# A change to a kernel

A Trainium2 kernel in raw Bass. Each change is traced through the code before it is run; then its result is given, and at the end why.

## The inputs

From the reference program:

~~~python
D_MODEL = 2048
BATCH = 1
SEQ = 256
DEPTH = 2
CHUNK = 64
NORM_EPS = 1e-6
NEG_INF = -1e30
A_HEADS = 16
A_KV_HEADS = 4
A_GROUP = A_HEADS // A_KV_HEADS
A_HEAD_DIM = 64
A_WINDOW = 128
A_WIN_CHUNKS = A_WINDOW // CHUNK
A_BAND = A_WIN_CHUNKS * CHUNK
REL_BUCKETS = 32
REL_MAX_DIST = 128
B_HEADS = 8
B_KEY_DIM = 128
B_VAL_DIM = 128
B_CONV = 4
LRU_WIDTH = D_MODEL
LRU_BLOCKS = 8
LRU_BLOCK_W = LRU_WIDTH // LRU_BLOCKS
LRU_C = 8.0
LRU_CONV = 4
D_FF = 4 * D_MODEL
N_EVEN = (DEPTH + 1) // 2
N_ODD = DEPTH // 2
A_Q = A_HEADS * A_HEAD_DIM
A_KV = A_KV_HEADS * A_HEAD_DIM
B_QK = B_HEADS * B_KEY_DIM
B_V = B_HEADS * B_VAL_DIM
B_CONV_CH = 2 * B_QK + B_V
EVEN_SPLITS = (A_Q, A_KV, A_KV, B_CONV_CH, B_V, B_HEADS, B_HEADS)
EVEN_IN = sum(EVEN_SPLITS)
EVEN_MIX = A_Q + B_V
kernel_name = 'hybrid_swa_gdn_rglru_block'
~~~

The reference program's inputs, by name, type and shape:

~~~text
x: float32 [1, 256, 2048]
norm_g: float32 [2, 4, 2048]
w_in_even: float32 [1, 2048, 5648]
w_out_even: float32 [1, 2048, 2048]
attn_sinks: float32 [1, 16]
rel_bias: float32 [32, 16]
gdn_conv_w: float32 [1, 4, 3072]
gdn_a_log: float32 [1, 8]
gdn_dt_bias: float32 [1, 8]
gdn_norm_g: float32 [1, 128]
w_in_odd: float32 [1, 2048, 4096]
w_out_odd: float32 [1, 2048, 2048]
rec_conv_w: float32 [1, 4, 2048]
rec_conv_b: float32 [1, 2048]
lru_gate_w: float32 [1, 2, 8, 256, 256]
lru_gate_b: float32 [1, 2, 2048]
lru_lambda: float32 [1, 2048]
w_up: float32 [2, 2048, 8192]
w_down: float32 [2, 8192, 2048]
~~~

## The kernel

This version passes the check below. Parts that the changes do not touch are left out, as marked.

~~~python
from contextlib import ExitStack
import concourse.bass as bass
from concourse import mybir
import numpy as np
ALU = mybir.AluOpType
ACT = mybir.ActivationFunctionType
AXX = mybir.AxisListType.X
F32 = mybir.dt.float32
F32R = mybir.dt.float32r
P = 128
T = 256
D = 2048
KT = D // P
EPS = 1e-6
NEG = -1e30
HEADS_A, KV_HEADS, DH = 16, 4, 64
HEADS_B = 8
C = 128
NCH = T // C
HG = 4
FF = 4 * D
LRU_C = 8.0
PAIR = 2
BW = 512
SLOTS = 4
BT = BW // P
EVEN_QKV, EVEN_GATE, EVEN_ATT = 6, 2, 3
PP_IN = D // (P * PAIR)
MLP_PARTS = 2
HT = FF // P // MLP_PARTS
UP_BLOCKS = HT // BT
PP_DOWN = HT // PAIR
MLP_PAIRS = MLP_PARTS * (UP_BLOCKS * PP_IN + (D // BW) * PP_DOWN)
PAIRS_EVEN_IN = (EVEN_QKV + EVEN_GATE + EVEN_ATT) * PP_IN
PAIRS_OUT = (D // BW) * PP_IN
PAIRS_ODD = 4 * PP_IN + 4 * (2 + PP_IN)
TOTAL_PAIRS = PAIRS_EVEN_IN + PAIRS_OUT + MLP_PAIRS + PAIRS_ODD + PAIRS_OUT + MLP_PAIRS
COL_G = 0
COL_CONVB = COL_G + 8 * KT
COL_GN = COL_CONVB + 4 * 24
COL_RCW = COL_GN + 1
COL_RCB = COL_RCW + 4 * KT
COL_GB = COL_RCB + KT
COL_LAM = COL_GB + 2 * KT
NCOLS = COL_LAM + KT
REL = 384
LEVELS = 7
K_ID, K_ONES, K_TRI = 0, P, 2 * P
K_LEV = 3 * P
NCONST = K_LEV + LEVELS * P
def t5_onehot():
    rel = np.arange(REL) - (T - 1)
    n = np.abs(rel)
    large = 8 + (np.log(np.maximum(n, 1).astype(np.float32) / np.float32(8)) / np.float32(np.log(16.0))
                 * np.float32(8)).astype(np.int32)
    b = np.where(rel > 0, 16, 0) + np.where(n < 8, n, np.minimum(large, 15))
    return (np.arange(32)[:, None] == b[None, :]).astype(np.float32)
def shape_constants():
    i = np.arange(P)
    c = np.zeros((P, NCONST), np.float32)
    c[:, K_ID:K_ID + P] = np.eye(P)
    c[:, K_ONES:K_ONES + P] = 1.0
    c[:, K_TRI:K_TRI + P] = i[:, None] <= i[None, :]
    for l in range(LEVELS):
        s = 1 << l
        j, q = i[:, None], i[None, :]
        c[:, K_LEV + l * P:K_LEV + (l + 1) * P] = (q // s == j // s + 1) & (q // (2 * s) == j // (2 * s))
    return c
def trunk(nc, x_d, stream_d, ba_d, cols_d, rows_d, rel_bias_d, const_d, onehot_d, out_d):
    bias_rows_d = nc.dram_tensor("bias_rows", (P, HEADS_A, REL), F32).ap()
    with ExitStack() as ctx:
        def sb(name, shape, dt=F32, where=ctx):
            return where.enter_context(nc.sbuf_tensor(name, shape, dt))
        sems = {}
        def S(name):
            if name not in sems:
                sems[name] = ctx.enter_context(nc.semaphore(name))
            return sems[name]
        ps = ctx.enter_context(nc.psum_tensor("ps", [P, 8, 512], F32))
        raw = sb("raw", [P, SLOTS, PAIR * BW])
        wH = sb("wH", [P, SLOTS, PAIR, BW], F32R)
        wL = sb("wL", [P, SLOTS, PAIR, BW], F32R)
# ... lines 83 to 88 left out
        r_post = sb("r_post", [P, T])
        ssq = sb("ssq", [P, BT, T])
        sq = sb("sq", [P, BT, T])
        ident, ones, tri = (con[:, k:k + P] for k in (K_ID, K_ONES, K_TRI))
        def g_col(layer, which, k):
            c0 = COL_G + (layer * 4 + which) * KT
            return cols[:, c0 + k:c0 + k + 1]
        eps_col = sb("eps_col", [P, 1])[:, 0:1]
        even = ExitStack()
# ... lines 98 to 105 left out
        with ExitStack() as tmp:
# ... lines 107 to 114 left out
            X = sb("X", [P, NCH, HG, C], where=tmp)
            XT = sb("XT", [P, NCH, HG, C], where=tmp)
# ... lines 117 to 120 left out
        MT = kb[:, :, :].rearrange("p h (c t) -> p c h t", c=NCH)
# ... lines 122 to 143 left out
            lc = sb("lc", [P, 8, KT], where=tmp)
# ... lines 145 to 147 left out
            ev = sb("ev", [P, BT, T], where=tmp)
        def MT4(c, h):
            return kb[:, :, :].rearrange("p h (c t) -> p (h c) t", c=NCH)[:, HG * c + h]
        UPS = {"up00": 0, "up01": 1, "up10": 2, "up11": 3}
        SECOND = {"down01": 0, "down11": 1}
        block = ctx.enter_context(nc.Block())
        starts, pair0, block0 = {}, 0, 0
        for name, blocks, pairs in (("even_in", 11, PAIRS_EVEN_IN), ("even_out", 4, PAIRS_OUT),
                                    ("up00", UP_BLOCKS, UP_BLOCKS * PP_IN), ("down00", 4, 4 * PP_DOWN),
                                    ("up01", UP_BLOCKS, UP_BLOCKS * PP_IN), ("down01", 4, 4 * PP_DOWN),
                                    ("odd_x", 4, 4 * PP_IN), ("odd_g", 4, 4 * (2 + PP_IN)),
                                    ("odd_out", 4, PAIRS_OUT),
                                    ("up10", UP_BLOCKS, UP_BLOCKS * PP_IN), ("down10", 4, 4 * PP_DOWN),
# ... lines 161 to 166 left out
            def __init__(self, eng, sem):
                self.eng, self.sem, self.n = eng, sem, 0
            def link(self, ins):
                ins.then_inc(self.sem, 1)
                self.n = self.n + 1
                self.eng.wait_ge(self.sem, self.n)
        def fori(eng, chain, count, per, body):
            n0 = chain.n
            with eng.Fori(0, count) as i:
                chain.n = n0 + i * per
                body(i)
            made = chain.n - (n0 + i * per) if False else per
            chain.n = n0 + count * made
        def rep(ap, n):
            return ap.unsqueeze(len(ap.shape)).to_broadcast(list(ap.shape) + [n])
        def tokens(ap):
            return ap.unsqueeze(1).to_broadcast([P, BT, T])
        def tiles(buf, i, n=BT):
            return buf[:, n * i:n * i + n] if isinstance(i, int) else buf[:, bass.ds(n * i, n)]
        def one(buf, i):
            return buf[:, i] if isinstance(i, int) else buf[:, bass.ds(i, 1)].rearrange("p o t -> p (o t)")
        def col(i):
            return cols[:, i:i + 1] if isinstance(i, int) else cols[:, bass.ds(i, 1)]
        def chunked(ap):
            return ap.rearrange("p h (c t) -> p c h t", c=NCH)
        STATS = {"even_pre": 0, "even_post": 1, "mlp0_pre": 2, "mlp0_post": 3,
                 "odd_pre": 4, "odd_post": 5, "mlp1_pre": 6, "mlp1_post": 7}
        PRES = {"even": 0, "mlp0": 1, "odd": 2, "mlp1": 3}
        LAYER = {"even": 0, "mlp0": 0, "odd": 1, "mlp1": 1}
        WHICH = {"even": 0, "mlp0": 2, "odd": 0, "mlp1": 2}
        lam = cols[:, COL_LAM:COL_LAM + KT]
        @block.sync
        def _(sp):
            sp.dma_start(cols[:, :], cols_d).then_inc(S("cols_in"), 16)
            for i in range(SLOTS):
                sp.dma_start(x[:, 4 * i:4 * i + 4], x_d[:, 4 * i:4 * i + 4]).then_inc(S(f"x_in{i}"), 16)
                sp.dma_start(raw[:, i], stream_d[i]).then_inc(S(f"raw_in{i}"), 16)
            with sp.Fori(1, TOTAL_PAIRS // SLOTS) as q:
                for i in range(SLOTS):
                    sp.wait_ge(S("lo_ready"), SLOTS * (q - 1) + i + 1)
                    sp.dma_start(raw[:, i], stream_d[bass.ds(SLOTS * q + i, 1)].rearrange("o p n -> (o p) n")
                                 ).then_inc(S(f"raw_in{i}"), 16)
            for i in range(4):
                sp.wait_ge(S("x_ready"), 3 * KT + 4 * i + 4)
                sp.dma_start(out_d[:, 4 * i:4 * i + 4], x[:, 4 * i:4 * i + 4]).then_inc(S("out_stored"), 16)
            sp.wait_ge(S("out_stored"), 64)
        @block.gpsimd
        def _(pool):
            pool.dma_start(con[:, :], const_d).then_inc(S("con_in"), 16)
            pool.dma_start(ba_w[:, :, :], ba_d).then_inc(S("ba_in"), 16)
            def add_squares(name):
                m = STATS[name]
                for i in range(1, 4):
                    pool.wait_ge(S("squared"), 4 * m + i + 1)
                    if i > 1:
                        pool.wait_ge(S("squares_added"), 3 * m + i - 1)
                    nc.gpsimd.tensor_tensor(ssq[:, :, :], ssq[:, :, :], sq[:, :, :], ALU.add
                                            ).then_inc(S("squares_added"), 1)
            add_squares("even_pre")
            pool.wait_ge(S("even_in_done"), 1)
            pool.dma_start(rows[:, :], rows_d).then_inc(S("rows_in"), 16)
            for g in range(2):
                for l in range(LEVELS):
                    if l == 0:
                        pool.wait_ge(S("at_ready"), g + 1)
                    else:
                        pool.wait_ge(S("p_ready"), 2 * (LEVELS * g + l))
                    if l == 1:
                        pool.wait_ge(S("xt0_ready"), g + 1)
                    mask = con[:, K_LEV + l * P:K_LEV + (l + 1) * P].unsqueeze(1).to_broadcast([P, 2 * HG, C])
                    nc.gpsimd.tensor_tensor(kb[:, :, :].rearrange("p h (c t) -> p (h c) t", c=NCH),
                                            At[:, :, :, :].rearrange("p c h t -> p (c h) t"), mask, ALU.mult
                                            ).then_inc(S("mt_ready"), 1)
            pool.wait_ge(S("gdn_done"), 1)
            pool.dma_start(rows_a[:, :], rows_d).then_inc(S("rows_a_in"), 16)
            pool.dma_start(rel_sb[:, :], rel_bias_d).then_inc(S("rel_in"), 16)
            pool.dma_start(oh_sb[:, :], onehot_d).then_inc(S("rel_in"), 16)
            for j in range(2):
                pool.dma_start(ksw[DH * j:DH * j + DH, :, :], att[DH * (1 - j):DH * (1 - j) + DH, 8:10, :]
                               ).then_inc(S("ksw_in"), 16)
            pool.wait_ge(S("brow_ready"), 1)
            pool.dma_start(bias_rows_d.rearrange("p h m -> h p m"),
                           brow[:, :].unsqueeze(1).to_broadcast([HEADS_A, P, REL])).then_inc(S("bias_stored"), 16)
            pool.wait_ge(S("bias_stored"), 16)
            skew = bass.AP(bias_rows_d.tensor, T - 1 - C, [[HEADS_A * REL - 1, P], [REL, HEADS_A], [1, T]])
            pool.dma_start(bias[:, :, :], skew).then_inc(S("bias_in"), 16)
            for name in list(STATS)[1:]:
                add_squares(name)
        @block.scalar
        def _(act):
            chain = Chain(act, S("act_chain"))
            ACTIVATE = nc.scalar.activation
            def split(q, i):
                s = i % SLOTS
                act.wait_ge(S(f"raw_in{s}"), 16 * (q + i // SLOTS) + 16)
                act.wait_ge(S("slots_free"), SLOTS * q + i + 1)
                ACTIVATE(wH[:, s], raw[:, s].rearrange("p (k n) -> p k n", k=PAIR), ACT.Copy
                         ).then_inc(S("hi_ready"), 1)
            def splits(q, i, a, b):
                for k in range(a, b):
                    split(q, i + SLOTS + k)
            def copy_low(q, done, B, s):
                act.wait_ge(S("slots_free"), SLOTS * q + done + SLOTS)
                ACTIVATE(lowp[:, s], ps[:, 4 * s:4 * s + 4, T:2 * T], ACT.Copy).then_inc(S("low_copied"), 1)
            def square(name, i, src):
                m = STATS[name]
                if i == 0 and m > 0:
                    act.wait_ge(S("sum_ready"), m)
                if i > 1:
                    act.wait_ge(S("squares_added"), 3 * m + i - 1)
                elif i == 1 and m > 0:
                    act.wait_ge(S("squares_added"), 3 * m)
                ACTIVATE(ssq[:, :, :] if i == 0 else sq[:, :, :], src, ACT.Square).then_inc(S("squared"), 1)
            def std(name, out, s):
                m = STATS[name]
                act.wait_ge(S("sum_ready"), m + 1)
                if name.endswith("_post") is False and m > 0:
                    pass
                ACTIVATE(out[:, :], ps[:, 4 * s + 3, 0:T], ACT.Sqrt, scale=1.0 / D, bias=eps_col
                         ).then_inc(S("std_ready"), 1)
            def operand(name):
                n = PRES[name]
                for k in range(KT):
                    if name == "even":
                        act.wait_ge(S(f"x_in{k // 4}"), 16)
                        act.wait_ge(S("cols_in"), 16)
                    else:
                        act.wait_ge(S("x_ready"), KT * (n - 1) + k + 1)
                    ACTIVATE(xs[:, k, 0, :], x[:, k, :], ACT.Copy, scale=g_col(LAYER[name], WHICH[name], k)
                             ).then_inc(S("xH_ready"), 1)
                    if name == "even" and k % 4 == 3:
                        split(0, k // 4)
                for i in range(4):
                    square(name + "_pre", i, x[:, 4 * i:4 * i + 4, :])
            act.wait_ge(S("eps_ready"), 1)
            operand("even")
            def even_block(b, q, s, func_out_of_previous):
                splits(q, 0, 0, 3)
                func_out_of_previous()
                splits(q, 0, 3, PP_IN)
                copy_low(q, PP_IN, b, s)
            def silu(b, out):
                act.wait_ge(S("preact_ready"), b + 1)
                ACTIVATE(out, cv[:, :, :], ACT.Silu).then_inc(S("silu_done"), 1)
            splits(0, 0, 0, PP_IN)
            copy_low(0, PP_IN, 0, 0)
            std("even_pre", r_pre, 1)
            even_block(1, 2, 1, lambda: silu(0, qkv[:, 0:4]))
            def two(i):
                for u in range(2):
                    b = 2 * i + 2 + u
                    even_block(b, 2 * b, u, lambda: silu(b - 1, qkv[:, bass.ds(4 * b - 4, 4)]))
# ... lines 319 to 381 left out
            for kv in range(KV_HEADS):
                act.wait_ge(S("max_ready"), kv + 1)
                for hh in range(4):
                    for c in range(NCH):
                        a, n = (0, C) if c == 0 else (C, 2 * C)
                        u = 4 * c + hh
                        ACTIVATE(sc[:, hh, a:a + n], sc[:, hh, a:a + n], ACT.Exp, bias=sm[:, 1, u:u + 1],
                                 accum_out=sm[:, 2, u:u + 1]).then_inc(S("exp_done"), 1)
                ACTIVATE(sm[:, 3, :], sm[:, 4, :], ACT.Exp).then_inc(S("exp_done"), 1)
                act.wait_ge(S("pt_mm"), 4 * kv + 4)
                ACTIVATE(pT[:, :, :], ps[:, 0:4, 0:3 * C], ACT.Copy).then_inc(S("pt_ready"), 1)
                for i in range(2):
                    act.wait_ge(S("att_o"), 2 * kv + i + 1)
                    ACTIVATE(xs[:, 2 * kv + i, 0, :], ps[:, 4 + i, 0:T], ACT.Copy).then_inc(S("aH_ready"), 1)
            def to_y(name, b, q, pairs, s, last):
                splits(q, 0, 0, pairs if not last else pairs - SLOTS)
                copy_low(q, pairs, 0, s)
            def out_phase(phase, name, pairs, q0, s0, squares=True, ends=False, extra={}):
                for b in range(4):
                    q = q0 + b * pairs // SLOTS
                    for p in range(pairs - SLOTS if ends and b == 3 else pairs):
                        splits(q, 0, p, p + 1)
                        if b == 0 and p in extra:
                            extra[p]()
                    copy_low(q, pairs, 0, (s0 + b) % 2)
                    if squares:
                        if phase in SECOND:
                            act.wait_ge(S("y_ready"), 4 * SECOND[phase] + b + 1)
                        else:
                            act.wait_ge(S("sets_free"), starts[phase][1] + b + 3)
                        square(name + "_post", b, y[:, 4 * b:4 * b + 4])
                if squares:
                    std(name + "_post", r_post, 0)
            def up_phase(phase, name):
                q0, B0 = starts[phase][0] // SLOTS, starts[phase][1]
                n0 = UPS[phase] * UP_BLOCKS
                def block_(b, s):
                    splits(q0 + 2 * b, 0, 0, PP_IN)
                    copy_low(q0 + 2 * b, PP_IN, 0, s)
                    if isinstance(b, int) and b == 0 and UPS[phase] % 2 == 0:
                        std(name + "_pre", r_pre, 1 - s)
                    act.wait_ge(S("relu_done"), n0 + b + 1)
                    ACTIVATE(tiles(hid, b)[:, :, 0, :], ev[:, :, :], ACT.Copy).then_inc(S("hidH"), 1)
                s0 = B0 % 2
                block_(0, s0)
                block_(1, 1 - s0)
                def two_(i):
                    for u in range(2):
                        block_(2 * i + 2 + u, (s0 + u) % 2)
                fori(act, chain, UP_BLOCKS // 2 - 1, 0, two_)
            def phase_args(phase):
                return starts[phase][0] // SLOTS, starts[phase][1] % 2
            out_phase("even_out", "even", PP_IN, *phase_args("even_out"))
            def mlp(l, name, ends):
                operand(name)
                up_phase(f"up{l}0", name)
                out_phase(f"down{l}0", name, PP_DOWN, *phase_args(f"down{l}0"), squares=False)
                up_phase(f"up{l}1", name)
                out_phase(f"down{l}1", name, PP_DOWN, *phase_args(f"down{l}1"), ends=ends)
            mlp(0, "mlp0", False)
            operand("odd")
            act.wait_ge(S("lam_abs"), 1)
            ACTIVATE(lc[:, 5, :], lc[:, 4, :], ACT.Exp, scale=-1.0).then_inc(S("lam_exp"), 1)
            p0, B0 = starts["odd_x"]
            def xb_high(b):
                act.wait_ge(S("xb_ready"), b + 1)
                ACTIVATE(xbs[:, 4 * b:4 * b + 4, 0, :], xb[:, 4 * b:4 * b + 4], ACT.Copy).then_inc(S("xbH"), 1)
            for b in range(4):
                s = (B0 + b) % 2
                for p in range(PP_IN):
                    splits(0, p0 + PP_IN * b + p, 0, 1)
                    if b > 0 and p == 5:
                        xb_high(b - 1)
                copy_low(0, p0 + PP_IN * (b + 1), 0, s)
                if b == 0:
                    std("odd_pre", r_pre, 1 - s)
            p0, B0 = starts["odd_g"]
            def sigmoids(it, u):
                s = (B0 + 3 * it + u) % 2
                act.wait_ge(S("slots_free"), p0 + 10 * it + u + 1 + SLOTS)
                for j in range(4):
                    sig = ACTIVATE(gt[:, u, j], ps[:, 4 * s + j, 0:T], ACT.Sigmoid,
                                   bias=col(COL_GB + KT * (j // 2) + 4 * it + 2 * u + j % 2))
                sig.then_inc(S("gates_out"), 1)
            def decays(it):
                act.wait_ge(S("gates_out"), 2 * it + 3)
                for u in range(2):
                    for j in range(2):
                        c_ = lc[:, 2, 4 * it + 2 * u + j:4 * it + 2 * u + j + 1]
                        ACTIVATE(th[:, u, j], gt[:, u, j], ACT.Tanh, scale=c_)
                        ACTIVATE(av[:, u, j], gt[:, u, j], ACT.Exp, scale=c_).then_inc(S("a_ready"), 1)
                act.wait_ge(S("a_ready"), 4 * it + 4)
                ACTIVATE(qv[:, :, :, :], av[:, :, :, :], ACT.Square).then_inc(S("a_squared"), 1)
            def root(it):
                act.wait_ge(S("q_ready"), it + 1)
                ACTIVATE(qv[:, :, :, :], qv[:, :, :, :], ACT.Sqrt, scale=-1.0).then_inc(S("q_sqrt"), 1)
            def gelu(it):
                act.wait_ge(S("ge_ready"), it + 1)
                ACTIVATE(ge[:, :, :], ge[:, :, :], ACT.Gelu_apprx_tanh).then_inc(S("gelu_done"), 1)
            def hg_high(it):
                act.wait_ge(S("hg_ready"), it + 1)
                ACTIVATE(xbs[:, 4 * it:4 * it + 4, 0, :], hv[:, :, :], ACT.Copy).then_inc(S("hgH"), 1)
# ... lines 484 to 503 left out
        def _(dve):
            chain = Chain(dve, S("dve_chain"))
            link = chain.link
            V = nc.vector
# ... lines 508 to 511 left out
            nc.vector.memset(zp[:, :, 0:3], 0.0)
            def split(q, i):
                s = i % SLOTS
                dve.wait_ge(S("hi_ready"), SLOTS * q + i + 1)
                V.tensor_tensor(wL[:, s], raw[:, s].rearrange("p (k n) -> p k n", k=PAIR), wH[:, s].bitcast(F32),
                                ALU.subtract).then_inc(S("lo_ready"), 1)
            def splits(q, i, a, b):
                for k in range(a, b):
                    split(q, i + SLOTS + k)
            def add_parts(out, B, s):
                dve.wait_ge(S("low_copied"), B + 1)
                V.tensor_tensor(out, ps[:, 4 * s:4 * s + 4, 0:T], lowp[:, s], ALU.add).then_inc(S("sets_free"), 1)
                dve.wait_ge(S("sets_free"), B + 3)
            def rstd(name, buf):
                dve.wait_ge(S("std_ready"), STATS[name] + 1)
                link(V.reciprocal(buf[:, :], buf[:, :]))
            def operand(name, k):
                dve.wait_ge(S("xH_ready"), KT * PRES[name] + k + 1)
                V.scalar_tensor_tensor(out=xs[:, k, 1, :], in0=x[:, k, :], scalar=g_col(LAYER[name], WHICH[name], k),
                                       in1=xs[:, k, 0, :].bitcast(F32), op0=ALU.mult, op1=ALU.subtract
                                       ).then_inc(S("xL_ready"), 1)
            def post(name, following):
                rstd(name + "_post", r_post)
                for k in range(0, KT + 2, 2):
                    if k < KT:
                        link(V.tensor_tensor(y[:, k:k + 2], y[:, k:k + 2],
                                             r_post[:, :].unsqueeze(1).to_broadcast([P, 2, T]), ALU.mult))
                        for j in range(k, k + 2):
                            V.scalar_tensor_tensor(out=x[:, j, :], in0=y[:, j, :],
                                                   scalar=g_col(LAYER[name], WHICH[name] + 1, j),
                                                   in1=x[:, j, :], op0=ALU.mult, op1=ALU.add
                                                   ).then_inc(S("x_ready"), 1)
                    if k > 0 and following is not None:
                        operand(following, k - 2)
                        operand(following, k - 1)
            def convolve(buf, out, tap_col, k0, bias_col=None, taps=range(4)):
                for tap in taps:
                    for j in range(BT):
                        w = col(tap_col(tap) + k0 + j)
                        src = buf[:, j, tap:tap + T]
                        if tap == 0 and bias_col is None:
                            last = V.tensor_scalar(out[:, j], src, w, None, ALU.mult)
                        elif tap == 0:
                            last = V.tensor_scalar(out[:, j], src, w, col(bias_col + k0 + j), ALU.mult, ALU.add)
                        else:
                            last = V.scalar_tensor_tensor(out=out[:, j], in0=src, scalar=w, in1=out[:, j],
                                                          op0=ALU.mult, op1=ALU.add)
                    if tap < 3:
                        link(last)
                return last
            def log1p(w_, z, p, e, out):
                link(V.tensor_scalar_add(w_, e, 2.0))
                link(V.reciprocal(w_, w_))
                link(V.tensor_tensor(w_, w_, e, ALU.mult))
                link(V.tensor_tensor(z, w_, w_, ALU.mult))
                link(V.tensor_scalar(p, z, 1.0 / 15, None, ALU.mult))
                for k in (13, 11, 9, 7, 5, 3):
                    link(V.scalar_tensor_tensor(out=p, in0=p, scalar=1.0 / k, in1=z, op0=ALU.add, op1=ALU.mult))
                link(V.scalar_tensor_tensor(out=p, in0=p, scalar=1.0, in1=w_, op0=ALU.add, op1=ALU.mult))
                link(V.tensor_scalar(out, p, 2.0, None, ALU.mult))
            for k in range(KT):
                operand("even", k)
                if k % 4 == 3:
                    split(0, k // 4)
            def even_block(b, q, s):
                splits(q, 0, 0, PP_IN)
                if not isinstance(b, int) or b < EVEN_QKV:
                    add_parts(zp[:, :, 3:3 + T], b, s)
                    if isinstance(b, int) and b == 0:
                        rstd("even_pre", r_pre)
                    link(V.tensor_tensor(zp[:, :, 3:3 + T], zp[:, :, 3:3 + T], tokens(r_pre[:, :]), ALU.mult))
                    if not isinstance(b, int) or b > 0:
                        dve.wait_ge(S("silu_done"), b)
                    convolve(zp, cv, lambda tap: COL_CONVB + tap * 24, 4 * b).then_inc(S("preact_ready"), 1)
                elif b < EVEN_QKV + EVEN_GATE:
                    dve.wait_ge(S("silu_done"), b)
                    add_parts(cv[:, :, :], b, s)
                    V.tensor_tensor(cv[:, :, :], cv[:, :, :], tokens(r_pre[:, :]), ALU.mult
                                    ).then_inc(S("preact_ready"), 1)
                else:
                    part = att[:, 4 * (b - 8):4 * (b - 8) + 4]
                    add_parts(part, b, s)
                    link(V.tensor_tensor(part, part, tokens(r_pre[:, :]), ALU.mult))
            even_block(0, 0, 0)
            even_block(1, 2, 1)
            def two(i):
                for u in range(2):
                    b = 2 * i + 2 + u
                    even_block(b, 2 * b, u)
# ... lines 601 to 730 left out
                    V.tensor_tensor(xs[:, 2 * kv + i, 1, :], ps[:, 4 + i, 0:T], xs[:, 2 * kv + i, 0, :].bitcast(F32),
                                    ALU.subtract).then_inc(S("aL_ready"), 1)
            dve.wait_ge(S("aL_ready"), 8)
            def out_phase(phase, pairs, part=0, ends=False, extra={}):
                q0, B0 = starts[phase][0] // SLOTS, starts[phase][1]
                for b in range(4):
                    s = (B0 + b) % 2
                    for p in range(pairs - SLOTS if ends and b == 3 else pairs):
                        if b == 0 and p in extra:
                            extra[p]()
                        splits(q0 + b * pairs // SLOTS, 0, p, p + 1)
                    dst = y[:, 4 * b:4 * b + 4]
                    add_parts(dst if part == 0 else ev[:, :, :], B0 + b, s)
                    if part == 1:
                        V.tensor_tensor(dst, dst, ev[:, :, :], ALU.add).then_inc(S("y_ready"), 1)
                        dve.wait_ge(S("y_ready"), 4 * SECOND[phase] + b + 1)
            def up_phase(phase, name):
                q0, B0 = starts[phase][0] // SLOTS, starts[phase][1]
                n0 = UPS[phase] * UP_BLOCKS
                def block_(b, s):
                    splits(q0 + 2 * b, 0, 0, PP_IN)
                    add_parts(ev[:, :, :], B0 + b, s)
                    if isinstance(b, int) and b == 0 and UPS[phase] % 2 == 0:
                        rstd(name + "_pre", r_pre)
                    link(V.tensor_tensor(ev[:, :, :], ev[:, :, :], tokens(r_pre[:, :]), ALU.mult))
                    V.scalar_tensor_tensor(out=ev[:, :, :], in0=ev[:, :, :], scalar=0.0, in1=ev[:, :, :],
                                           op0=ALU.max, op1=ALU.mult).then_inc(S("relu_done"), 1)
                    dve.wait_ge(S("hidH"), n0 + b + 1)
                    V.tensor_tensor(tiles(hid, b)[:, :, 1, :], ev[:, :, :], tiles(hid, b)[:, :, 0, :].bitcast(F32),
                                    ALU.subtract).then_inc(S("hidL"), 1)
                s0 = B0 % 2
                block_(0, s0)
                block_(1, 1 - s0)
                def two_(i):
                    for u in range(2):
                        block_(2 * i + 2 + u, (s0 + u) % 2)
                fori(dve, chain, UP_BLOCKS // 2 - 1, 2, two_)
            def mlp(l, name, following):
                up_phase(f"up{l}0", name)
                out_phase(f"down{l}0", PP_DOWN)
                up_phase(f"up{l}1", name)
                out_phase(f"down{l}1", PP_DOWN, part=1, ends=following is None)
                post(name, following)
            out_phase("even_out", PP_IN)
            post("even", "mlp0")
            mlp(0, "mlp0", "odd")
            V.memset(zpo[:, :, 0:3], 0.0)
            link(V.tensor_scalar(lc[:, 3, :], lam, -1.0, None, ALU.mult))
            V.tensor_tensor(lc[:, 4, :], lc[:, 3, :], lam, ALU.max).then_inc(S("lam_abs"), 1)
            dve.wait_ge(S("lam_exp"), 1)
            log1p(lc[:, 2, :], lc[:, 6, :], lc[:, 7, :], lc[:, 5, :], lc[:, 4, :])
            link(V.scalar_tensor_tensor(out=lc[:, 4, :], in0=lc[:, 3, :], scalar=0.0, in1=lc[:, 4, :],
# ... lines 783 to 785 left out
            def odd_conv(b, step):
                dst = xb[:, 4 * b:4 * b + 4]
                if step == 0:
                    add_parts(zpo[:, :, 3:3 + T], Bx0 + b, (Bx0 + b) % 2)
                    if b == 0:
                        rstd("odd_pre", r_pre)
                    link(V.tensor_tensor(zpo[:, :, 3:3 + T], zpo[:, :, 3:3 + T], tokens(r_pre[:, :]), ALU.mult))
                if step < 4:
                    last = convolve(zpo, dst, lambda tap: COL_RCW + tap * KT, 4 * b, COL_RCB, taps=[step])
                    if step == 3:
                        last.then_inc(S("xb_ready"), 1)
                else:
                    dve.wait_ge(S("xbH"), b + 1)
                    V.tensor_tensor(xbs[:, 4 * b:4 * b + 4, 1, :], dst, xbs[:, 4 * b:4 * b + 4, 0, :].bitcast(F32),
                                    ALU.subtract).then_inc(S("xbL"), 1)
            CONV_AT = {0: 0, 1: 1, 2: 2, 3: 3, 6: 4}
            for b in range(4):
                for p in range(PP_IN):
                    if b > 0 and p in CONV_AT:
                        odd_conv(b - 1, CONV_AT[p])
                    splits(0, px0 + PP_IN * b + p, 0, 1)
            pg0, Bg0 = starts["odd_g"]
            def gate_branch(it):
                add_parts(ge[:, :, :], Bg0 + it, (Bg0 + 3 * it + 2) % 2)
                V.tensor_tensor(ge[:, :, :], ge[:, :, :], tokens(r_pre[:, :]), ALU.mult).then_inc(S("ge_ready"), 1)
            def gated(it):
                dve.wait_ge(S("gelu_done"), it + 1)
                V.tensor_tensor(hv[:, :, :], hv[:, :, :], ge[:, :, :], ALU.mult).then_inc(S("hg_ready"), 1)
            def hg_low(it):
                dve.wait_ge(S("hgH"), it + 1)
                V.tensor_tensor(xbs[:, 4 * it:4 * it + 4, 1, :], hv[:, :, :],
                                xbs[:, 4 * it:4 * it + 4, 0, :].bitcast(F32), ALU.subtract).then_inc(S("hgL"), 1)
# ... lines 818 to 841 left out
                                                        ALU.mult, ALU.add)
                        link(last)
            odd_tail = {0: lambda: gate_branch(3), 1: lambda: gated(3), 3: lambda: hg_low(3)}
            out_phase("odd_out", PP_IN, extra=odd_tail)
            post("odd", "mlp1")
            mlp(1, "mlp1", None)
        @block.tensor
        def _(pe):
            MM = nc.tensor.matmul
            chain = Chain(pe, S("pe_chain"))
            def pair(q, i, s, k0, operand, first, last, ready=None):
                slot = i % SLOTS
                pe.wait_ge(S("lo_ready"), SLOTS * q + i + 1)
                for kk in range(PAIR):
                    k = k0 + kk
                    if ready is not None:
                        ready(k)
                    xhl = operand[:, k] if isinstance(k, int) else operand[:, bass.ds(k, 1)].rearrange("p o a t -> p (o a) t")
                    for j in range(BT):
                        MM(ps[:, 4 * s + j, :], wH[:, slot, kk, j * P:(j + 1) * P], xhl,
                           start=first and kk == 0, stop=False)
                        mm = MM(ps[:, 4 * s + j, 0:T], wL[:, slot, kk, j * P:(j + 1) * P], xhl[:, 0, :],
                                start=False, stop=last and kk == PAIR - 1)
                mm.then_inc(S("slots_free"), 1)
            def gate_block(it, u, q, i, s, k0):
# ... lines 867 to 879 left out
                mm.then_inc(S("slots_free"), 1)
            def whole_block(q, i0, B, s, pairs, operand, ready=None, stat=None, k0=0):
                pe.wait_ge(S("sets_free"), B + 1)
                for p in range(pairs):
                    if stat is not None and p == pairs - 1:
                        sums(stat, 1 - s)
                    pair(q, i0 + p, s, k0 + PAIR * p, operand, p == 0, p == pairs - 1, ready)
            def sums(name, s):
                m = STATS[name]
                pe.wait_ge(S("squares_added"), 3 * m + 3)
                for j in range(BT):
                    mm = MM(ps[:, 4 * s + 3, 0:T], ones, ssq[:, j], start=j == 0, stop=j == BT - 1)
                mm.then_inc(S("sum_ready"), 1)
            def behind_norm(phase, name, blocks, body_rest):
                pass
            xs_ready = lambda name: (lambda k: pe.wait_ge(S("xL_ready"), KT * PRES[name] + k + 1))
# ... lines 896 to 898 left out
            def two(i):
                whole_block(4 * i + 2, 0, 2 * i + 1, 1, PP_IN, xs)
                whole_block(4 * i + 4, 0, 2 * i + 2, 0, PP_IN, xs)
# ... lines 902 to 907 left out
                    MM(ps[:, 0, 32 * c:32 * c + 16], xs[:, k, 1, C * c:C * c + C], ba_s[:, k, 0], start=False,
                       stop=k == KT - 1)
            for c in range(NCH):
                for j in range(BT):
                    mm = MM(ps[:, 1, c:c + 1], ssq[:, j, C * c:C * c + C], ones[:, 0:1], start=j == 0, stop=j == BT - 1)
            mm.then_inc(S("ba_done"), 1)
            for i in range(4):
                pe.wait_ge(S("qk_squared"), i + 1)
# ... lines 916 to 921 left out
            MM(ps[:, 3, 0:16], tri, tok[:, 13, :], start=True, stop=True)
            MM(ps[:, 3, 16:32], ones, tok[:, 13, :], start=True, stop=True).then_inc(S("gam_mm"), 1)
            pe.wait_ge(S("gam_ready"), 1)
            for g in range(2):
# ... lines 926 to 1036 left out
            def out_phase(phase, pairs, operand, ready, stat=None):
                q0, B0 = starts[phase][0] // SLOTS, starts[phase][1]
                s0 = B0 % 2
                def two_(i):
                    for u in range(2):
                        b = 2 * i + u
                        whole_block(q0 + b * (pairs // SLOTS), 0, B0 + b, (s0 + u) % 2, pairs, operand, ready)
                fori(pe, chain, 2, 0, two_)
                if stat is not None:
                    sums(stat, 0)
            def behind(phase, name, blocks):
                q0, B0 = starts[phase][0] // SLOTS, starts[phase][1]
                s0 = B0 % 2
                whole_block(q0, 0, B0, s0, PP_IN, xs, xs_ready(name), name + "_pre")
                pe.wait_ge(S("std_ready"), STATS[name + "_pre"] + 1)
                whole_block(q0 + 2, 0, B0 + 1, 1 - s0, PP_IN, xs)
                def two_(i):
                    for u in range(2):
                        b = 2 * i + 2 + u
                        whole_block(q0 + 2 * b, 0, B0 + b, (s0 + u) % 2, PP_IN, xs)
                fori(pe, chain, blocks // 2 - 1, 0, two_)
            def up_rest(phase):
                q0, B0 = starts[phase][0] // SLOTS, starts[phase][1]
                s0 = B0 % 2
                def two_(i):
                    for u in range(2):
                        b = 2 * i + u
                        whole_block(q0 + 2 * b, 0, B0 + b, (s0 + u) % 2, PP_IN, xs)
                fori(pe, chain, UP_BLOCKS // 2, 0, two_)
            def hid_ready(phase):
                return lambda k: pe.wait_ge(S("hidL"), UPS[phase] * UP_BLOCKS + k // BT + 1) if k % BT == 0 else None
            def mlp(l, name):
                behind(f"up{l}0", name, UP_BLOCKS)
                out_phase(f"down{l}0", PP_DOWN, hid, hid_ready(f"up{l}0"))
                up_rest(f"up{l}1")
                out_phase(f"down{l}1", PP_DOWN, hid, hid_ready(f"up{l}1"), name + "_post")
# ... lines 1073 to 1078 left out
            def gates(it, q, i0, sA):
                gate_block(it, 0, q, i0, sA, 4 * it)
                gate_block(it, 1, q, i0 + 1, 1 - sA, 4 * it + 2)
                pe.wait_ge(S("gates_out"), 2 * it + 2)
                whole_block(q, i0 + 2, Bg0 + it, sA, PP_IN, xs)
            def two_gates(i):
                gates(2 * i, qg0 + 5 * i, 0, Bg0 % 2)
                gates(2 * i + 1, qg0 + 5 * i, 10, (Bg0 + 1) % 2)
# ... lines 1087 to 1091 left out
def kernel(**inputs):
# ... lines 1093 to 1095 left out
    def by_tile(w):
        return w.reshape(-1, P).T
    def stream(w):
        k, n = w.shape
        return w.reshape(k // (PAIR * P), PAIR, P, n // BW, BW).transpose(3, 0, 2, 1, 4).reshape(-1, P, PAIR * BW)
    we = a["w_in_even"][0]
    nqkv = EVEN_QKV * BW
    even = np.concatenate([we[:, 1536:1536 + nqkv + 1024], we[:, :1536]], axis=1)
# ... lines 1104 to 1107 left out
    def mlp(l):
        for h in range(MLP_PARTS):
            f = slice(h * HT * P, (h + 1) * HT * P)
            parts.append(stream(a["w_up"][l][:, f]))
            parts.append(stream(a["w_down"][l][f]))
# ... lines 1113 to 1118 left out
    arrays = {
# ... lines 1120 to 1124 left out
        "row_params": np.tile(np.concatenate([a["gdn_dt_bias"][0], a["gdn_a_log"][0], a["attn_sinks"][0]]), (P, 1)),
# ... lines 1126 to 1132 left out
    args = [nc.dram_tensor(n, v.shape, mybir.dt.from_np(v.dtype), kind="ExternalInput").ap()
            for n, v in arrays.items()]
    args.append(nc.dram_tensor("out_t", (P, KT, T), F32, kind="ExternalOutput").ap())
# ... lines 1136 to 1139 left out
~~~

## The check

Each version is built for the chip and then run in the instruction-level simulator with its race detector on. The run must end, and the outputs must be finite and agree with the reference within bounds. A version can fail by a data race, a semaphore race, a deadlock, NaN or inf, wrong values, a read of memory that it has not written, or a refusal by the build. The simulator fills memory that was never written with NaN and refuses most reads of bytes that still belong to an earlier tile.

## Change 1, to the kernel above

~~~diff
--- before.py
+++ after.py
@@ -148,6 +148,9 @@
             ev = sb("ev", [P, BT, T], where=tmp)
         def MT4(c, h):
             return kb[:, :, :].rearrange("p h (c t) -> p (h c) t", c=NCH)[:, HG * c + h]
+        EARLY = KT // 2 - 2
+        def first_split(phase, b):
+            return EARLY if phase in ("up00", "up10") and isinstance(b, int) and b == 0 else 0
         UPS = {"up00": 0, "up01": 1, "up10": 2, "up11": 3}
         SECOND = {"down01": 0, "down11": 1}
         block = ctx.enter_context(nc.Block())
@@ -200,7 +203,8 @@
             sp.dma_start(cols[:, :], cols_d).then_inc(S("cols_in"), 16)
             for i in range(SLOTS):
                 sp.dma_start(x[:, 4 * i:4 * i + 4], x_d[:, 4 * i:4 * i + 4]).then_inc(S(f"x_in{i}"), 16)
-                sp.dma_start(raw[:, i], stream_d[i]).then_inc(S(f"raw_in{i}"), 16)
+                for j in ((0, 1), (2,), (3,), ())[i]:
+                    sp.dma_start(raw[:, j], stream_d[j]).then_inc(S(f"raw_in{j}"), 16)
             with sp.Fori(1, TOTAL_PAIRS // SLOTS) as q:
                 for i in range(SLOTS):
                     sp.wait_ge(S("lo_ready"), SLOTS * (q - 1) + i + 1)
@@ -216,10 +220,10 @@
             pool.dma_start(ba_w[:, :, :], ba_d).then_inc(S("ba_in"), 16)
             def add_squares(name):
                 m = STATS[name]
-                for i in range(1, 4):
+                for i in (1, 2):
                     pool.wait_ge(S("squared"), 4 * m + i + 1)
                     if i > 1:
-                        pool.wait_ge(S("squares_added"), 3 * m + i - 1)
+                        pool.wait_ge(S("squares_added"), 2 * m + 1)
                     nc.gpsimd.tensor_tensor(ssq[:, :, :], ssq[:, :, :], sq[:, :, :], ALU.add
                                             ).then_inc(S("squares_added"), 1)
             add_squares("even_pre")
@@ -273,9 +277,7 @@
                 if i == 0 and m > 0:
                     act.wait_ge(S("sum_ready"), m)
                 if i > 1:
-                    act.wait_ge(S("squares_added"), 3 * m + i - 1)
-                elif i == 1 and m > 0:
-                    act.wait_ge(S("squares_added"), 3 * m)
+                    act.wait_ge(S("squares_added"), 2 * m + i - 1)
                 ACTIVATE(ssq[:, :, :] if i == 0 else sq[:, :, :], src, ACT.Square).then_inc(S("squared"), 1)
             def std(name, out, s):
                 m = STATS[name]
@@ -284,7 +286,7 @@
                     pass
                 ACTIVATE(out[:, :], ps[:, 4 * s + 3, 0:T], ACT.Sqrt, scale=1.0 / D, bias=eps_col
                          ).then_inc(S("std_ready"), 1)
-            def operand(name):
+            def operand(name, q):
                 n = PRES[name]
                 for k in range(KT):
                     if name == "even":
@@ -294,12 +296,14 @@
                         act.wait_ge(S("x_ready"), KT * (n - 1) + k + 1)
                     ACTIVATE(xs[:, k, 0, :], x[:, k, :], ACT.Copy, scale=g_col(LAYER[name], WHICH[name], k)
                              ).then_inc(S("xH_ready"), 1)
-                    if name == "even" and k % 4 == 3:
-                        split(0, k // 4)
-                for i in range(4):
-                    square(name + "_pre", i, x[:, 4 * i:4 * i + 4, :])
+                    if name == "even" and k % 2 == 1 and k // 2 < SLOTS:
+                        split(0, k // 2)
+                    if k % 2 == 1 and k > 4:
+                        splits(q, 0, k // 2 - 2, k // 2 - 1)
+                    if k % 4 == 3:
+                        square(name + "_pre", k // 4, x[:, k - 3:k + 1, :])
             act.wait_ge(S("eps_ready"), 1)
-            operand("even")
+            operand("even", 0)
             def even_block(b, q, s, func_out_of_previous):
                 splits(q, 0, 0, 3)
                 func_out_of_previous()
@@ -308,7 +312,7 @@
             def silu(b, out):
                 act.wait_ge(S("preact_ready"), b + 1)
                 ACTIVATE(out, cv[:, :, :], ACT.Silu).then_inc(S("silu_done"), 1)
-            splits(0, 0, 0, PP_IN)
+            splits(0, 0, EARLY, PP_IN)
             copy_low(0, PP_IN, 0, 0)
             std("even_pre", r_pre, 1)
             even_block(1, 2, 1, lambda: silu(0, qkv[:, 0:4]))
@@ -399,7 +403,9 @@
             def out_phase(phase, name, pairs, q0, s0, squares=True, ends=False, extra={}):
                 for b in range(4):
                     q = q0 + b * pairs // SLOTS
-                    for p in range(pairs - SLOTS if ends and b == 3 else pairs):
+                    own = pairs - SLOTS if ends and b == 3 else pairs
+                    final = squares and b == 3 and not ends
+                    for p in range(own - final):
                         splits(q, 0, p, p + 1)
                         if b == 0 and p in extra:
                             extra[p]()
@@ -412,11 +418,13 @@
                         square(name + "_post", b, y[:, 4 * b:4 * b + 4])
                 if squares:
                     std(name + "_post", r_post, 0)
+                    if not ends:
+                        splits(q, 0, pairs - 1, pairs)
             def up_phase(phase, name):
                 q0, B0 = starts[phase][0] // SLOTS, starts[phase][1]
                 n0 = UPS[phase] * UP_BLOCKS
                 def block_(b, s):
-                    splits(q0 + 2 * b, 0, 0, PP_IN)
+                    splits(q0 + 2 * b, 0, first_split(phase, b), PP_IN)
                     copy_low(q0 + 2 * b, PP_IN, 0, s)
                     if isinstance(b, int) and b == 0 and UPS[phase] % 2 == 0:
                         std(name + "_pre", r_pre, 1 - s)
@@ -433,25 +441,26 @@
                 return starts[phase][0] // SLOTS, starts[phase][1] % 2
             out_phase("even_out", "even", PP_IN, *phase_args("even_out"))
             def mlp(l, name, ends):
-                operand(name)
+                operand(name, starts[f"up{l}0"][0] // SLOTS)
                 up_phase(f"up{l}0", name)
                 out_phase(f"down{l}0", name, PP_DOWN, *phase_args(f"down{l}0"), squares=False)
                 up_phase(f"up{l}1", name)
                 out_phase(f"down{l}1", name, PP_DOWN, *phase_args(f"down{l}1"), ends=ends)
             mlp(0, "mlp0", False)
-            operand("odd")
-            act.wait_ge(S("lam_abs"), 1)
-            ACTIVATE(lc[:, 5, :], lc[:, 4, :], ACT.Exp, scale=-1.0).then_inc(S("lam_exp"), 1)
+            operand("odd", starts["odd_x"][0] // SLOTS)
             p0, B0 = starts["odd_x"]
             def xb_high(b):
                 act.wait_ge(S("xb_ready"), b + 1)
                 ACTIVATE(xbs[:, 4 * b:4 * b + 4, 0, :], xb[:, 4 * b:4 * b + 4], ACT.Copy).then_inc(S("xbH"), 1)
             for b in range(4):
                 s = (B0 + b) % 2
-                for p in range(PP_IN):
+                for p in range(EARLY if b == 0 else 0, PP_IN):
                     splits(0, p0 + PP_IN * b + p, 0, 1)
                     if b > 0 and p == 5:
                         xb_high(b - 1)
+                    if b == 1 and p == 1:
+                        act.wait_ge(S("lam_abs"), 1)
+                        ACTIVATE(lc[:, 5, :], lc[:, 4, :], ACT.Exp, scale=-1.0).then_inc(S("lam_exp"), 1)
                 copy_low(0, p0 + PP_IN * (b + 1), 0, s)
                 if b == 0:
                     std("odd_pre", r_pre, 1 - s)
@@ -530,8 +539,10 @@
                 V.scalar_tensor_tensor(out=xs[:, k, 1, :], in0=x[:, k, :], scalar=g_col(LAYER[name], WHICH[name], k),
                                        in1=xs[:, k, 0, :].bitcast(F32), op0=ALU.mult, op1=ALU.subtract
                                        ).then_inc(S("xL_ready"), 1)
-            def post(name, following):
+            def post(name, following, q):
                 rstd(name + "_post", r_post)
+                if following is not None:
+                    splits(q, -1, 0, 1)
                 for k in range(0, KT + 2, 2):
                     if k < KT:
                         link(V.tensor_tensor(y[:, k:k + 2], y[:, k:k + 2],
@@ -544,6 +555,8 @@
                     if k > 0 and following is not None:
                         operand(following, k - 2)
                         operand(following, k - 1)
+                        if k > 4:
+                            splits(q, 0, k // 2 - 3, k // 2 - 2)
             def convolve(buf, out, tap_col, k0, bias_col=None, taps=range(4)):
                 for tap in taps:
                     for j in range(BT):
@@ -571,10 +584,12 @@
                 link(V.tensor_scalar(out, p, 2.0, None, ALU.mult))
             for k in range(KT):
                 operand("even", k)
-                if k % 4 == 3:
-                    split(0, k // 4)
+                if k % 2 == 1 and k // 2 < SLOTS:
+                    split(0, k // 2)
+                if k % 2 == 1 and k > 4:
+                    splits(0, 0, k // 2 - 2, k // 2 - 1)
             def even_block(b, q, s):
-                splits(q, 0, 0, PP_IN)
+                splits(q, 0, EARLY if isinstance(b, int) and b == 0 else 0, PP_IN)
                 if not isinstance(b, int) or b < EVEN_QKV:
                     add_parts(zp[:, :, 3:3 + T], b, s)
                     if isinstance(b, int) and b == 0:
@@ -731,11 +746,12 @@
                     V.tensor_tensor(xs[:, 2 * kv + i, 1, :], ps[:, 4 + i, 0:T], xs[:, 2 * kv + i, 0, :].bitcast(F32),
                                     ALU.subtract).then_inc(S("aL_ready"), 1)
             dve.wait_ge(S("aL_ready"), 8)
-            def out_phase(phase, pairs, part=0, ends=False, extra={}):
+            def out_phase(phase, pairs, part=0, before_norm=False, ends=False, extra={}):
                 q0, B0 = starts[phase][0] // SLOTS, starts[phase][1]
                 for b in range(4):
                     s = (B0 + b) % 2
-                    for p in range(pairs - SLOTS if ends and b == 3 else pairs):
+                    own = pairs - SLOTS if ends and b == 3 else pairs
+                    for p in range(own - (b == 3 and before_norm and not ends)):
                         if b == 0 and p in extra:
                             extra[p]()
                         splits(q0 + b * pairs // SLOTS, 0, p, p + 1)
@@ -748,7 +764,7 @@
                 q0, B0 = starts[phase][0] // SLOTS, starts[phase][1]
                 n0 = UPS[phase] * UP_BLOCKS
                 def block_(b, s):
-                    splits(q0 + 2 * b, 0, 0, PP_IN)
+                    splits(q0 + 2 * b, 0, first_split(phase, b), PP_IN)
                     add_parts(ev[:, :, :], B0 + b, s)
                     if isinstance(b, int) and b == 0 and UPS[phase] % 2 == 0:
                         rstd(name + "_pre", r_pre)
@@ -769,11 +785,12 @@
                 up_phase(f"up{l}0", name)
                 out_phase(f"down{l}0", PP_DOWN)
                 up_phase(f"up{l}1", name)
-                out_phase(f"down{l}1", PP_DOWN, part=1, ends=following is None)
-                post(name, following)
-            out_phase("even_out", PP_IN)
-            post("even", "mlp0")
+                out_phase(f"down{l}1", PP_DOWN, part=1, before_norm=True, ends=following is None)
+                post(name, following, starts["odd_x"][0] // SLOTS)
+            out_phase("even_out", PP_IN, before_norm=True)
+            post("even", "mlp0", starts["up00"][0] // SLOTS)
             mlp(0, "mlp0", "odd")
+            splits(starts["odd_x"][0] // SLOTS, 0, EARLY, PP_IN)
             V.memset(zpo[:, :, 0:3], 0.0)
             link(V.tensor_scalar(lc[:, 3, :], lam, -1.0, None, ALU.mult))
             V.tensor_tensor(lc[:, 4, :], lc[:, 3, :], lam, ALU.max).then_inc(S("lam_abs"), 1)
@@ -800,8 +817,8 @@
                                     ALU.subtract).then_inc(S("xbL"), 1)
             CONV_AT = {0: 0, 1: 1, 2: 2, 3: 3, 6: 4}
             for b in range(4):
-                for p in range(PP_IN):
-                    if b > 0 and p in CONV_AT:
+                for p in range(PP_IN if b > 0 else 0):
+                    if p in CONV_AT:
                         odd_conv(b - 1, CONV_AT[p])
                     splits(0, px0 + PP_IN * b + p, 0, 1)
             pg0, Bg0 = starts["odd_g"]
@@ -842,8 +859,8 @@
                                                         ALU.mult, ALU.add)
                         link(last)
             odd_tail = {0: lambda: gate_branch(3), 1: lambda: gated(3), 3: lambda: hg_low(3)}
-            out_phase("odd_out", PP_IN, extra=odd_tail)
-            post("odd", "mlp1")
+            out_phase("odd_out", PP_IN, before_norm=True, extra=odd_tail)
+            post("odd", "mlp1", starts["up10"][0] // SLOTS)
             mlp(1, "mlp1", None)
         @block.tensor
         def _(pe):
@@ -886,9 +903,12 @@
                     pair(q, i0 + p, s, k0 + PAIR * p, operand, p == 0, p == pairs - 1, ready)
             def sums(name, s):
                 m = STATS[name]
-                pe.wait_ge(S("squares_added"), 3 * m + 3)
+                pe.wait_ge(S("squares_added"), 2 * m + 2)
                 for j in range(BT):
-                    mm = MM(ps[:, 4 * s + 3, 0:T], ones, ssq[:, j], start=j == 0, stop=j == BT - 1)
+                    MM(ps[:, 4 * s + 3, 0:T], ones, ssq[:, j], start=j == 0, stop=False)
+                pe.wait_ge(S("squared"), 4 * m + 4)
+                for j in range(BT):
+                    mm = MM(ps[:, 4 * s + 3, 0:T], ones, sq[:, j], start=False, stop=j == BT - 1)
                 mm.then_inc(S("sum_ready"), 1)
             def behind_norm(phase, name, blocks, body_rest):
                 pass
@@ -908,8 +928,9 @@
                     MM(ps[:, 0, 32 * c:32 * c + 16], xs[:, k, 1, C * c:C * c + C], ba_s[:, k, 0], start=False,
                        stop=k == KT - 1)
             for c in range(NCH):
-                for j in range(BT):
-                    mm = MM(ps[:, 1, c:c + 1], ssq[:, j, C * c:C * c + C], ones[:, 0:1], start=j == 0, stop=j == BT - 1)
+                for j in range(2 * BT):
+                    half = (ssq, sq)[j // BT][:, j % BT, C * c:C * c + C]
+                    mm = MM(ps[:, 1, c:c + 1], half, ones[:, 0:1], start=j == 0, stop=j == 2 * BT - 1)
             mm.then_inc(S("ba_done"), 1)
             for i in range(4):
                 pe.wait_ge(S("qk_squared"), i + 1)
~~~

### Trace

1. The hunks, in order.
- `EARLY = KT // 2 - 2` is 6; `first_split` returns 6 for block 0 of up00 and up10, else 0.
- sync: initial raw loads are regrouped as (0,1),(2),(3),() among the x loads; semaphores `raw_in{j}`.
- gpsimd: two adds per statistic instead of three; `squares_added` counts 2 per norm.
- scalar `square`: its waits on `squares_added` are renumbered, and the i==1 wait is removed.
- scalar `operand(name, q)`: even-phase initial splits move to k=1,3,5,7; early splits are added at k=5..15; squares are interleaved.
- scalar: start block, `out_phase`, `up_phase` and odd_x loops skip or defer those splits; the `lam_exp` activation moves to b=1, p=1.
- vector: `post`, the even operand loop, `even_block`, `out_phase`, `up_phase` and the odd loops change to match.
- tensor: `sums` adds four matmuls over `sq`; the `ba` column sums read `ssq` and `sq`.

2. Regrouped raw loads. Indices 0,1,2,3 are each loaded once, each with its own semaphore. Scalar still waits `raw_in{s}` at 16 for the first load and 32 for the second. `split(q,i)` waits `16 * (q + i // SLOTS) + 16`, so i=4 gives 32. This closes there.

3. Squares. For m=0, ACT writes `ssq` (squared 1) and `sq` (2); Pool adds (added 1); ACT i=2 waits 2m+1=1; Pool waits squared 3 and added 1, then adds (2); ACT i=3 waits 2m+2-1... the formula is `2 * m + i - 1`, so i=2 gives 1 and i=3 gives 2. PE waits added 2 and squared 4. For m=1 the values are 3, 4, and squared 8. The removed i==1 wait protected `sq`: now PE's `sum_ready` m covers both PE's reading of `sq` and Pool's earlier adds, and ACT waits for it at i==0 ahead of i==1 on the same queue. Closed by `act.wait_ge(S("sum_ready"), m)`.

4. The new matmuls continue one accumulation in bank 4s+3: start only on the first `ssq` matmul, stop on the last `sq` one. No other group enters that bank between them, because `sums` issues both loops together. The `ba` sums read `sq` later; whether the q/k norm code reuses `sq` before `ba_done` lies in lines left out, so nothing is concluded.

5. Even-phase splits on scalar, run by hand. `if name == "even" and k % 2 == 1 and k // 2 < SLOTS: split(0, k // 2)`, then `if k % 2 == 1 and k > 4: splits(q, 0, k // 2 - 2, k // 2 - 1)`, where `splits` calls `split(q, i + SLOTS + k)`.
- k=1: pair 0. k=3: pair 1.
- k=5: pair 2, then 5//2-2=0, so pair 4.
- k=7: pair 3, then pair 5.
- k=9: pair 6; k=11: 7; k=13: 8; k=15: 9.
The issue order is 0,1,2,4,3,5,6,... Pair 4 overtakes pair 3. The semaphores count splits in order, so do the waits still name the right one?

6. Vector runs the same order: at k=5 `split(0, 2)` then split 4; at k=7 `split(0, 3)` then split 5. Split 4 waits `hi_ready` >= 5. Scalar's increments are pair 2 → 3, pair 4 → 4, pair 3 → 5. So vector waits at k=5 until scalar reaches k=7. Can scalar reach it? Scalar's split 4 needs `slots_free` 5, meaning pair 0 is done (four initial credits, as `copy_low`'s 4q+done+4 implies), and `raw_in0` at 32. Pair 0 needs xL for k=0,1 and lo_ready 1, both already given; the raw refill needs lo_ready 1. Scalar's k=6,7 copies need only x loads, and split 3 needs `slots_free` 4. No cycle: `hi_ready` reaches 5 and vector continues.

7. `lo_ready` counts on vector: pair 0 → 1, pair 1 → 2, pair 2 → 3, pair 4 → 4, then operands 6 and 7, then pair 3 → 5. PE's `pair` for i=3 does `pe.wait_ge(S("lo_ready"), SLOTS * q + i + 1)`, which is 4. That value is posted by pair 4's subtraction, not pair 3's. The remaining wait is `ready(k)`: kk=0 has k=6 and needs xL_ready 7, posted by operand 6. Vector issues operand 7 and split 3 after that. PE may therefore read `wL[:, 3, 0, ...]` for kk=0 while split 3 is unissued or in flight. `wH[3]` is ordered, since vector saw `hi_ready` 5 before posting 4. `wL[3]` is not: nothing between operand 6's increment and PE's first `wL` matmul includes split 3. At kk=1 xL_ready 8 does not cover it either, since split 3 follows operand 7.

8. The same count misleads sync. For q=1, i=3 it waits `lo_ready` SLOTS*(1-1)+3+1 = 4, then loads pair 7 into `raw[:, 3]`. Vector's split 3, `V.tensor_tensor(wL[:, s], raw[:, s]..., wH[:, s]...)` with s=3, still has to read pair 3's bytes from that buffer. Scalar's read is complete through `hi_ready` 5, but vector's read is ordered with neither the DMA's issue nor its landing. The DMA write and the vector read of `raw[3]` are thus unordered on every schedule. No later wait repairs it, as split 3 itself waits only for `hi_ready` 4.

9. Does PE reading an early `wL[3]` count as a never-written read instead? In the first trip slot 3 of `wL` has no earlier writer, so that depends on whether PE gets there before vector's split 3. PE must first run pairs 1 and 2, so timing decides. The missing order does not depend on timing.

10. Remaining places. Other phases: deferred scalar split after `std` is `splits(q, 0, pairs - 1, pairs)`, pair index next start + 3; vector's `splits(q, -1, 0, 1)` is `split(q, 3)` of the next phase, the same pair. Then scalar k=5..15 gives pairs 4..9 of the phase; vector's post at k=6..16 gives k//2-3 = 0..5, the same six. Order is monotone there because the initial four are complete. The odd_x remainder, `splits(starts["odd_x"][0] // SLOTS, 0, EARLY, PP_IN)`, supplies the last two on vector and `range(EARLY ...)` on scalar. `lam_exp` at b=1 comes after vector's `lam_abs`, which needs only split work from block 0. These close.

11. Weighing. The norm restructuring and later phases hold. The even-phase reorder breaks the counting of `lo_ready`: value 4 stands for pair 4 while both PE and sync take it for pair 3. The unordered access pairs on `raw[3]` and `wL[3]` exist on every schedule, at the very start of the run. NaN, unwritten reads and wrong values would be consequences that depend on timing. The forecast is a data race reported by the detector.

Verdict before the run: it fails with a data race (chance of passing: 4 in 100).

### Result

The version read memory that it had not written, or went out of bounds.

~~~text
RuntimeError: Attempt to read data for sbuf tensor wL (id: 8) accessed memory that's uninitialized
~~~

## Trying a fix

Step 7 already found this fault. The tensor named in the message, `wL` (id 8), is what PE reads for pair 3: `lo_ready` 4 came from pair 4, so slot 3 had no low part. Pairs 0 to 3 must be split before the first early split, on both engines.

~~~diff
--- before.py
+++ after.py
@@ -297,6 +297,6 @@
                     ACTIVATE(xs[:, k, 0, :], x[:, k, :], ACT.Copy, scale=g_col(LAYER[name], WHICH[name], k)
                              ).then_inc(S("xH_ready"), 1)
-                    if name == "even" and k % 2 == 1 and k // 2 < SLOTS:
-                        split(0, k // 2)
+                    if name == "even" and k < SLOTS:
+                        split(0, k)
                     if k % 2 == 1 and k > 4:
                         splits(q, 0, k // 2 - 2, k // 2 - 1)
@@ -585,6 +585,6 @@
             for k in range(KT):
                 operand("even", k)
-                if k % 2 == 1 and k // 2 < SLOTS:
-                    split(0, k // 2)
+                if k < SLOTS:
+                    split(0, k)
                 if k % 2 == 1 and k > 4:
                     splits(0, 0, k // 2 - 2, k // 2 - 1)
~~~

Pairs 0 to 3 are now split at k=0 to 3 and pairs 4 to 9 at k=5 to 15 on both engines, so every `hi_ready` and `lo_ready` count names its own pair. The initial raw loads wait for nothing, so splitting pair 3 at k=3 closes no cycle. Pair 4 needs pair 0 done, which operands 0 and 1 allow. The remaining risk is a left-out writer of `sq` ahead of the `ba` sums, which the first fault could have hidden. Chance of passing: 82 in 100.

The patched version failed with a data race.

~~~text
PsumBankConflict: PSUM bank conflict (core 0): Activation READ(ps) and the earlier PE WRITE(ps) both use PSUM bank 3, partitions 0-31, and nothing orders them: the earlier instruction is PE instruction #2679 and engine Activation is only synchronized with PE instructions through #2675. Two engines may not access one 2048-byte PSUM bank within the same 32-partition quadrant at the same time, reads included and whether or not their bytes overlap (here partitions 0-127 on PE and 0-127 on Activation): the bank is one single-ported RAM per partition and the hardware does not arbitrate. On trn2 the NEFF runs to completion and NRT reports TRAINIUM_NC_ERROR_TYPE_PSUM_COLLISION (NRT_EXEC_COMPLETED_WITH_ERR, code 1004), a colliding read can return corrupted data and a colliding Activation or DVE write is mostly dropped; measured for every pairing of a PE write, an Activation read or write and a DVE read or write in one block, clean across quadrants and across banks. Order the two with a semaphore wait, or put them on different banks. (neuron-cc's scheduler fences such pairs, in a pass concours
~~~

### A second try, on top of the first

The `wL` fault no longer shows; the message, cut at its end, names another. In `even_out` `B0` is 11, so block 3 fills set 0, banks 0 to 3, and `sums(stat, 0)` writes bank 3 too. PE #2675 is likely the last pair's matmul, which `copy_low` waits for through `slots_free`, and #2679 the fourth `ssq` matmul. The wait for `squares_added` 3m+3 used to follow block 3's square, and so `sets_free` or `y_ready`. Now 2m+2 needs only block 2's square, so PE restarts bank 3 before `copy_low` and `add_parts` have read it. With `sums` kept in bank 3, the repair must order it after both reads. Block 3's `add_parts` raises `sets_free` to `B0 + 6`, after `low_copied`. A wait in tensor's `out_phase` covers every post norm, all with odd `B0`. Another bank would also change `std`.

~~~diff
--- before.py
+++ after.py
@@ -1065,4 +1065,5 @@
                 fori(pe, chain, 2, 0, two_)
                 if stat is not None:
+                    pe.wait_ge(S("sets_free"), B0 + 6)
                     sums(stat, 0)
             def behind(phase, name, blocks):
~~~

Block B is admitted at `sets_free` B+1 and its own `add_parts` makes it B+3, so `B0 + 6` is exact for block `B0 + 3`. Vector reaches that increment without needing `sum_ready`, so no cycle forms, and the next increment needs PE's later block. The pre norms write bank 3 only after x was updated, which follows the earlier reads. What remains is a left-out direct call of `sums` or a fault in a later phase that this conflict hid. Chance of passing: 83 in 100.

The patched version passed the check.

The run confirms that both patches together pass; the patched version was not run on a chip. They cure both faults. The wait for `B0 + 6` gives up the first four `ssq` matmuls running before block 3 is read. That it covers every post norm is partly a guess: the `even_out` and `odd_out` calls on tensor are left out. "The pre norms write bank 3" fails for `even_pre`: `std("even_pre", r_pre, 1)` reads bank 7, and no `x` update precedes it.

## Why change 1 failed

The first rule comes from the code: a count names a pair only if pairs finish in index order. Before the change, `split(0, k // 4)` gave pairs 0 to 3 at k = 3, 7, 11, 15, and pair 4 came only after that loop, so value 4 could only mean pair 3.

The second fault has its own rule, from the Trainium skill's page on PSUM: two engines may not access one bank and quadrant at the same time, and a matmul that starts a group overwrites the old result. A finished block therefore keeps its bank until its readers are done. `whole_block` waits on `sets_free` for this, but `sums` has no such wait. The wait for all four squares supplied it by a detour: block 3's square itself waited for `sets_free` or `y_ready`. Cutting the adds to two removed the detour, and `squared` is waited for only after the first four matmuls.

Both faults could do harm on a chip. No semaphore orders the write of `wL[:, 3]` before the matmul, so stale bytes can be multiplied. In bank 3, `start=j == 0` can replace sums that have not been read, and the two engines can collide.

The trace in hindsight. The first cause was found in steps 5 to 7; the ranking failed. Step 9 says "timing decides", and step 11 then demotes the unwritten read to a consequence and puts the race first.

Step 9 did not run that timing. Scalar's split 4 waits for `raw_in0` at 32, a refill issued only after all the initial loads, and vector's split 4 waits for `hi_ready` 5. PE has pairs 1 and 2 released meanwhile, so it is likely already waiting when `lo_ready` 4 and `xL_ready` 7 arrive. Vector still has operand 7 and a subtraction of 1024 elements per partition to do.

Step 8's fault is real in the code as well; no message reports it, and the patched version's order removes it.

The second fault was missed. Step 4 asks whether another group enters the bank between the two loops of `sums`, but not whether the block that was there before has been read. Step 3 checks what the renumbered waits do for `ssq` and `sq`, not what the old wait did for the bank. Step 11's "The norm restructuring and later phases hold" rests on both.

To carry over. When splits counted by one semaphore are reordered, list the count each one posts against the index each waiter assumes. If the buffer a released reader takes has no earlier writer, compare the reader's earliest start with the write, since the unwritten read can be reported before the race. When a wait is lowered to a smaller count, list everything the old count implied, the release of the PSUM bank included.
